# A change to a kernel

A Trainium2 kernel in raw Bass. Each change is traced through the code before it is run; then its result is given, and at the end why.

## The inputs

From the reference program:

~~~python
D_MODEL = 1024
BATCH = 1
SEQ = 512
DEPTH = 1
HG_HEADS = 4
HG_KDIM = 128
HG_VDIM = 128
HG_WIDTH = HG_HEADS * HG_KDIM
HG_CHUNK = 64
ATT_GROUPS = ((128, 1), (512, 4), (2048, 16))
ATT_HEADS_PER_GROUP = 4
ATT_HEAD_DIM = 128
N_ATT_HEADS = ATT_HEADS_PER_GROUP * len(ATT_GROUPS)
ATT_QKV_WIDTH = N_ATT_HEADS * ATT_HEAD_DIM
ATT_WIDTH = ATT_HEADS_PER_GROUP * ATT_HEAD_DIM
ATT_BLOCK = 128
ALIBI_MAX = 8.0
COL_WIDTHS = (HG_WIDTH, HG_WIDTH, HG_HEADS * HG_VDIM, HG_HEADS * HG_VDIM,
              ATT_QKV_WIDTH, ATT_QKV_WIDTH, ATT_QKV_WIDTH, D_MODEL, D_MODEL)
IN_COLS = sum(COL_WIDTHS)
D_FF = 2816
CONV_W = 3
N_MOD = 6
EPS = 1e-6
kernel_name = "hybrid_hgrn2_dilated_attn_convffn_adaln"
_drawn_inputs = setup_inputs
def setup_inputs(seed: int = 0) -> dict:
    key = jax.random.key(seed)
    ks = jax.random.split(key, 18)
    nrm = jax.random.normal
    f32 = jnp.float32
    D = D_MODEL
    return {
        "x": nrm(ks[0], (BATCH, SEQ, D), f32),
        "c": nrm(ks[1], (BATCH, D), f32),
        "w_ada": nrm(ks[2], (DEPTH, D, N_MOD * D), f32) * (0.5 * D ** -0.5),
        "b_ada": nrm(ks[3], (DEPTH, N_MOD * D), f32) * 0.01,
        "g_norm_mix": 1.0 + 0.02 * nrm(ks[4], (DEPTH, D), f32),
        "w_in": nrm(ks[5], (DEPTH, D, IN_COLS), f32) * D ** -0.5,
        "lb_logits": 0.1 * nrm(ks[6], (DEPTH + 1, HG_WIDTH), f32),
        "g_hg_norm": 1.0 + 0.02 * nrm(ks[7], (DEPTH, HG_HEADS, HG_VDIM), f32),
        "w_branch_a": nrm(ks[8], (DEPTH, HG_HEADS * HG_VDIM, D), f32) * (HG_HEADS * HG_VDIM) ** -0.5,
        "w_branch_b": nrm(ks[9], (DEPTH, ATT_WIDTH, D), f32) * ATT_WIDTH ** -0.5,
        "w_out": nrm(ks[10], (DEPTH, D, D), f32) * D ** -0.5,
        "g_norm_ffn": 1.0 + 0.02 * nrm(ks[11], (DEPTH, D), f32),
        "w_up": nrm(ks[12], (DEPTH, D, 2 * D_FF), f32) * D ** -0.5,
        "conv_w": nrm(ks[13], (DEPTH, CONV_W, D_FF), f32) * CONV_W ** -0.5,
        "conv_b": 0.01 * nrm(ks[14], (DEPTH, D_FF), f32),
        "w_down": nrm(ks[15], (DEPTH, D_FF, D), f32) * D_FF ** -0.5,
        "g_final": 1.0 + 0.02 * nrm(ks[16], (D,), f32),
    }
def setup_inputs(seed=0):
    import zlib
    import numpy as np
    out = dict(_drawn_inputs(seed))
    spreads = {}
    factors = {'b_ada': 3.143,
     'g_norm_mix': 4.412,
     'lb_logits': 8.0,
     'g_hg_norm': 7.074,
     'g_norm_ffn': 13.767,
     'conv_b': 39.059,
     'g_final': 8.287}
    for name, (base, spread) in spreads.items():
        noise = np.random.default_rng([zlib.crc32(name.encode()), seed]).standard_normal(out[name].shape)
        drawn = base * np.exp(spread * noise) if base else spread * noise
        out[name] = __import__('jax').numpy.asarray(drawn.astype(out[name].dtype))
    for name, factor in factors.items():
        out[name] = (out[name] * factor).astype(out[name].dtype)
    return out
~~~

## The kernel

This version passes the check below. Parts that the changes do not touch are left out, as marked.

~~~python
from contextlib import ExitStack
import numpy as np
import concourse.bass as bass
from concourse import mybir
F32 = mybir.dt.float32
F32R = mybir.dt.float32r
I8 = mybir.dt.int8
ALU = mybir.AluOpType
ACT = mybir.ActivationFunctionType
AX_X = mybir.AxisListType.X
P = 128
D = 1024
S = 512
KT = D // P
TT = S // P
# ... lines 16 to 23 left out
D_FF = 2816
FT = D_FF // P
EPS = 1e-6
# ... lines 27 to 37 left out
U_OUT = U_B + 2
U_UP = U_OUT + 4
# ... lines 40 to 66 left out
def plan_banks():
    uses, table, turn = [0] * 8, {}, {"gemm": 0, "small": 0, "start": 0, "fourth": 0, "turn": 0}
    def use(name, pool):
# ... lines 70 to 73 left out
        table[name] = (b, uses[b])
# ... lines 75 to 86 left out
    for u in range(U_UP):
        if u >= 2:
            for t in range(tiles_of(u)):
                use(("g", u, t), "gemm")
        for name in small_products(u):
            use(name, "small")
    for half in range(2):
# ... lines 94 to 100 stand in the diff
        table[("y", b // 2, b % 2)] = (b, uses[b])
    return table
def tiles_of(u):
    if U_PAIR <= u < U_HG:
        p, what = divmod(u - U_PAIR, 3)
        return 4 if what == 2 and pair(p)[2] == 1 else 2
    if U_HI <= u < U_PAIR or U_A <= u < U_UP:
# ... lines 108 to 146 left out
BANKS = plan_banks()
# ... lines 148 to 155 left out
def layer_kernel(nc, x, c, w_ada, b_ada, g_norm_mix, w_in, lb_logits, g_hg_norm, w_branch_a, w_branch_b, w_out,
                 g_norm_ffn, w_up, conv_w, conv_b, w_down, g_final, out):
    with ExitStack() as ctx:
# ... lines 159 to 161 left out
        raw = [at(f"w_raw{i}", 120 + 8 * i, [P, 2048]) for i in range(2)]
        whi = [at(f"w_hi{i}", 136 + 8 * i, [P, 2048], F32R) for i in range(2)]
        wlo = [at(f"w_lo{i}", 152 + 8 * i, [P, 2048], F32R) for i in range(2)]
# ... lines 165 to 167 left out
        h_hi = at("h_hi", 168, [P, KT, S], F32R)
        h_lo = at("h_lo", 184, [P, KT, S], F32R)
# ... lines 170 to 209 left out
        x1 = at("x1", 48, [P, TT, D])
        g1_row = at("g1_row", 72, [P, D])
        g2_row = at("g2_row", 112, [P, D])
        gf_row = at("gf_row", 108, [P, D])
# ... lines 214 to 217 left out
        conv = at("conv", 44, [P, 2, S])
        gelu = at("gelu", 116, [P, 2, S])
        xg = at("xg", 168, [P, TT, D])
        squares = at("squares", 184, [P, TT, D])
# ... lines 222 to 227 left out
        def small(name, cols, rows=P, dt=F32):
# ... lines 229 to 252 left out
        ssq = small("ssq", 12)
        ssp = small("ssp", 16)
        mean3 = small("mean3", 4)
        rstd = small("rstd", 12)
# ... lines 257 to 261 left out
        mhalf = small("mhalf", 4)
# ... lines 263 to 265 left out
        bank = [ctx.enter_context(nc.psum_tensor(f"bank{i}", [P, 512], F32)) for i in range(8)]
        def sem(name):
            return ctx.enter_context(nc.semaphore(name))
        full = [sem(f"bank_full{b}") for b in range(8)]
        free = [sem(f"bank_free{b}") for b in range(8)]
        raw_in = [sem(f"raw_in{i}") for i in range(2)]
        hi_done = sem("hi_done")
        share_in = [sem(f"share_in{j}") for j in range(KT // 2)]
        hi_share, lo_share = sem("hi_share"), sem("lo_share")
        lo_done = sem("lo_done")
# ... lines 276 to 286 left out
        gf_in = sem("gf_in")
# ... lines 288 to 294 left out
        sq_done = sem("sq_done")
        rstd_done = sem("rstd_done")
# ... lines 297 to 299 left out
        h2_lo_done = [[sem(f"h2_lo_{eng}_half{half}") for eng in ("dve", "pool")] for half in range(2)]
# ... lines 301 to 312 left out
        nmax_done, prob_done = sem("nmax_done"), sem("prob_done")
        pick_done = sem("pick_done")
        mdiff_done, wexp_done, crow_done = sem("mdiff_done"), sem("wexp_done"), sem("crow_done")
        ybfull_done, ybhi_done, yblo_done = sem("ybfull_done"), sem("ybhi_done"), sem("yblo_done")
        mfull_done, mhi_done, mlo_done = sem("mfull_done"), sem("mhi_done"), sem("mlo_done")
# ... lines 318 to 325 stand in the diff
            if n:
                eng.wait_ge(free[b], n)
            return bank[b]
        def filled(ins, name):
            ins.then_inc(full[BANKS[name][0]], 1)
        def ready(eng, name):
            b, n = BANKS[name]
            eng.wait_ge(full[b], n + 1)
            return bank[b]
        def release(ins, name):
            ins.then_inc(free[BANKS[name][0]], 1)
        def evacuated(eng, name):
            b, n = BANKS[name]
            eng.wait_ge(free[b], n + 1)
        def scaled_before(n):
            return START_ADA.index(n) * (KT - MOD_KTS)
        def h_part(k):
            return h_tmp[:, k % 4, :]
        HALF = [slice(0, S // 2), slice(S // 2, S)]
# ... lines 345 to 351 stand in the diff
            eng.wait_ge(h2_lo_done[half][h2_low_engine(half, k)], h2_low_count(half, k))
        def cols_of(w, c0):
            return w[0][:, bass.ds(c0, 256)].rearrange("(k p) c -> p k c", p=P)
        def unit_source(u):
            if u < U_PAIR:
# ... lines 357 to 369 left out
        out_tok = out[0].rearrange("(t p) d -> p t d", p=P)
        block = ctx.enter_context(nc.Block())
        @block.sync
        def _(sp):
            def rows(dst, r0, src, n):
                sp.dma_start(dst[r0:r0 + n, :], src).then_inc(vec_in, 16)
            def load_unit(u, src, slot):
                sp.wait_ge(hi_done, u - 1)
                sp.wait_ge(lo_done, u - 1)
                width = src.shape[2]
                sp.dma_start(raw[slot][:, :].rearrange("p (k c) -> p k c", c=width), src).then_inc(raw_in[slot], 16)
            sp.dma_start(c_rows[:, :], c.rearrange("b (k p) -> (b k) p", p=P)).then_inc(c_in, 16)
            for step, n in START:
                if step == "x":
                    for t in range(TT):
                        sp.dma_start(x_in[:, t, :], x_tok[:, t, :]).then_inc(x_in_s[t], 16)
# ... lines 386 to 393 left out
                if step == "ada":
                    sp.dma_start(ada[n][:, :, :], cols_of(w_ada, 256 * n)).then_inc(ada_in[n], 16)
                if step == "share":
                    for u in range(2):
                        sp.dma_start(raw[u][:, 512 * n:512 * n + 512].rearrange("p (k c) -> p k c", c=256),
                                     unit_source(u)[:, 2 * n:2 * n + 2, :]).then_inc(share_in[n], 16)
                if step == "unit":
                    sp.wait_ge(part_done, 5)
                    sp.dma_start(raw[2][:, :].rearrange("p (k c) -> p k c", c=256), unit_source(n)).then_inc(raw_in[0], 16)
            for u in range(U_UP):
                if u == U_B + 2:
                    ready(sp, ("g", U_B - 1, 3))
                    sp.wait_ge(yblo_done, HEADS)
                    sp.dma_start(x1[:, :, :], x_tok).then_inc(x_again, 16)
                    sp.dma_start(gf_row[:, :], g_final.rearrange("(a d) -> a d", a=1).broadcast_to([P, D])).then_inc(gf_in, 16)
                if u >= 3:
                    load_unit(u, unit_source(u), u % 2)
                if u == MOD_SLOT:
                    ready(sp, ("o", HEADS - 1))
                for n in MOD_UNITS.get(u, ()):
                    if n >= MOD_FIRST + 2:
                        sp.wait_ge(part_done, n - 1)
                    sp.dma_start(ada2[n % 2][:, :, :], cols_of(w_ada, 256 * n)).then_inc(ada2_in[n % 2], 16)
            with sp.Fori(0, FT // 2) as i:
                load_unit(2 * i + U_UP, cols_of(w_up, i * 256), 0)
                load_unit(2 * i + U_UP + 1, cols_of(w_up, i * 256 + D_FF), 1)
            def down_rows(i):
                return w_down[0][bass.ds(i * 256, 256), :].rearrange("(k p) c -> p k c", p=P)
            with sp.Fori(0, FT // 4) as i:
# ... lines 423 to 436 stand in the diff
            def link(ins):
                n_chain[0] += 1
                ins.then_inc(pchain, 1)
                pool.wait_ge(pchain, n_chain[0])
            def select(t, pattern, base, mult, op=ALU.is_ge, fill=0.0):
                link(pool.affine_select(out=t, in_=t, compare_op=op, fill=fill, base=base, pattern=pattern,
                                        channel_multiplier=mult))
            link(pool.memset(ident[:, :], 0.0))
            select(ident[:, :], [[-1, P]], 0, 1, ALU.not_equal, 1.0)
            link(pool.memset(ones[:, :], 1.0))
            link(pool.memset(mhalf[:, :], -0.5))
            pool.memset(epsc[:, :], EPS).then_inc(consts, 1)
            def inverse_root(first, n):
                cols = slice(first, first + n)
                link(pool.tensor_scalar(rstd[:, cols], ssq[:, cols], 1.0 / D, EPS, ALU.mult, ALU.add))
                pool.tensor_tensor(rstd[:, cols], rstd[:, cols], mhalf[:, 0:n], ALU.pow).then_inc(rstd_done, 1)
            def build_distances():
                link(pool.memset(diag[:, :], 1.0))
                select(diag[:, :].rearrange("p (a t) -> p a t", a=4), [[0, 4], [1, P]], 0, -1, ALU.is_equal)
                for dist, n in ((dist0, 2), (dist1, 1)):
                    link(pool.iota(dist[:, :], [[-1, n * P]], base=(n - 1) * P, channel_multiplier=1,
# ... lines 458 to 462 left out
            def build_masks(levels):
                for j in levels:
# ... lines 465 to 467 left out
                    link(pool.memset(masks[:, j, :], 1.0))
# ... lines 469 to 472 left out
            def low_h(k):
                pool.wait_ge(h_hi_done, k + 1)
                pool.tensor_tensor(h_lo[:, k, :], h_part(k), h_hi[:, k, :].bitcast(F32),
                                   ALU.subtract).then_inc(h_lo_done[1], 1)
            def low_h2(half, k):
                pool.wait_ge(h2_hi_done, half * KT + k + 1)
                pool.tensor_tensor(h_lo[:, k, HALF[half]], h2_part(half, k), h_hi[:, k, HALF[half]].bitcast(F32),
                                   ALU.subtract).then_inc(h2_lo_done[half][1], 1)
            def root2(t):
                pool.wait_ge(ssq_done, t + 1)
                pool.tensor_tensor(rstd[:, TT + t:TT + t + 1], ssq[:, TT + t:TT + t + 1], mhalf[:, 0:1],
# ... lines 484 to 491 stand in the diff
                    for k in range(MOD_KTS + 1, KT):
                        pool.wait_ge(scaled_done, scaled_before(n) + k - MOD_KTS + 1)
                        ins = pool.tensor_tensor(unit[:, MOD_KTS, :], unit[:, MOD_KTS, :], unit[:, k, :], ALU.add)
                        if k < KT - 1:
                            link(ins)
                    ins.then_inc(rest_done, 1)
                if step == "x":
                    pool.wait_ge(sq_done, TT)
                    inverse_root(0, TT)
                if step == "share":
                    for u in range(2):
                        cols = slice(512 * n, 512 * n + 512)
                        if n < KT // 2 - 1:
                            pool.wait_ge(hi_share, 2 * n + u + 1)
                        else:
                            pool.wait_ge(hi_done, u + 1)
                        pool.tensor_tensor(wlo[u][:, cols], raw[u][:, cols], whi[u][:, cols].bitcast(F32),
                                           ALU.subtract).then_inc(lo_share if n < KT // 2 - 1 else lo_done, 1)
                if step == "h":
                    low_h(2 * n + 1)
            low_part(2, 2)
            build_distances()
            for u, levels in ((3, (0,)), (4, (1, 2)), (5, (3, 4, 5))):
                low_part(u, u % 2)
                build_masks(levels)
            with pool.Fori(0, U_UP // 2 - 3) as i:
                low_part(2 * i + 6, 0)
                low_part(2 * i + 7, 1)
            low_part(U_UP, 0)
# ... lines 521 to 551 stand in the diff
                bufs = slot if bufs is None else bufs
                act.wait_ge(raw_in[slot], landed - 16)
                act.activation(whi[bufs][:, :], raw[bufs][:, :], ACT.Copy).then_inc(hi_done, 1)
            def unit_high(u):
                if u > U_DOWN + 1:
                    act.wait_ge(down_used, u - 1 - U_DOWN)
                elif u == 2:
                    act.wait_ge(part_done, 4)
                elif u > 2:
# ... lines 561 to 564 left out
            def first_h(j):
                act.wait_ge(mod1_done, j + 1)
                for k in (2 * j, 2 * j + 1):
# ... lines 568 to 570 left out
                    release(act.activation(h_part(k), b[:, :], ACT.Identity, scale=a1[:, k:k + 1],
                                           bias=mod[:, k:k + 1]), ("xT", 0, k))
                for k in (2 * j, 2 * j + 1):
                    evacuated(act, ("xT", 0, k))
                    act.activation(h_hi[:, k, :], h_part(k), ACT.Copy).then_inc(h_hi_done, 1)
# ... lines 576 to 578 left out
            for step, n in START:
# ... lines 580 to 584 left out
                if step == "x":
                    for t in range(TT):
                        act.wait_ge(x_in_s[t], 16)
                        act.activation(squares[:, t, :], x_in[:, t, :], ACT.Square,
                                       accum_out=ssq[:, t:t + 1]).then_inc(sq_done, 1)
                if step == "xn":
                    act.wait_ge(rstd_done, 1)
                    for t in range(TT // 2):
                        act.activation(xn_in[:, t, :], x_in[:, t, :], ACT.Copy, scale=rstd[:, t:t + 1]).then_inc(xn_done[0], 1)
                if step == "share":
# ... lines 595 to 598 left out
                    for u in range(2):
                        cols = slice(512 * n, 512 * n + 512)
                        act.activation(whi[u][:, cols], raw[u][:, cols],
                                       ACT.Copy).then_inc(hi_share if n < KT // 2 - 1 else hi_done, 1)
# ... lines 603 to 670 left out
            def softmax_exp(p):
                g, h0, _ = pair(p)
                for hh in range(2):
                    act.wait_ge(nmax_done, 2 * p + hh + 1)
                    at_ = 0
                    for q in range(TT):
                        n = sum(b[0] == q for b in blocks_of(p)) * P
                        col = (g * TT + q) * HEADS + h0 + hh
# ... lines 679 to 697 left out
            def evacuate(u):
# ... lines 699 to 709 left out
                elif U_PAIR <= u < U_HG:
# ... lines 711 to 719 left out
                elif U_HG <= u < U_GA:
# ... lines 721 to 730 left out
                elif U_GA <= u < U_A:
# ... lines 732 to 737 left out
                elif U_B <= u < U_OUT:
# ... lines 739 to 742 left out
                        act.wait_ge(mfull_done, f + 1)
                        act.activation(m_hi[:, f, :], sgb[:, f, :], ACT.Copy).then_inc(mhi_done, 1)
                elif u >= U_OUT:
                    v = u - U_OUT
                    for t in range(TT):
# ... lines 748 to 754 stand in the diff
                                       ACT.Square, accum_out=ssp[:, 4 * t + v:4 * t + v + 1]).then_inc(ssp_done, 1)
            def xn_again(t, cols):
                act.wait_ge(rstd_done, 2 + t)
                act.activation(xn_ffn[:, t, cols], x1[:, t, cols], ACT.Copy,
                               scale=rstd[:, TT + t:TT + t + 1]).then_inc(xn2_done[t], 1)
            def high_h2(half, k):
                j = k // 2
                b, n = BANKS["xT2", half, j]
                if k % 2:
                    evacuated(act, ("xT2", half, k // 2))
                else:
                    act.wait_ge(h2_tmp_done, half * KT // 2 + k // 2 + 1)
                act.activation(h_hi[:, k, HALF[half]], h2_part(half, k), ACT.Copy).then_inc(h2_hi_done, 1)
            for u in range(U_UP):
                if u >= 2:
# ... lines 770 to 815 stand in the diff
                return pe.matmul(o, lhsT, rhs, start=start, stop=stop, **kw)
            def transpose(o, i):
                return pe.transpose(o, i, ident[0:i.shape[0], 0:i.shape[0]])
            pe.wait_ge(consts, 1)
            pe.wait_ge(c_in, 16)
# ... lines 821 to 826 left out
            def modulation(b, col, n, sums):
                pe.wait_ge(part_done, n + 1)
                for t in range(2):
                    ins = mm(b[:, col + t:col + t + 1], sums[:, t * P:(t + 1) * P], ones[:, 0:1])
# ... lines 831 to 839 left out
            def unit_parts(u, slot, width):
                pe.wait_ge(lo_done, u + 1)
                return [w[slot][:, :].rearrange("p (k c) -> p k c", c=width) for w in (whi, wlo)]
            def three_passes(o, lhs, rhs, k, last_k, start=None, skip=False):
                for i, (a, bb) in enumerate(((0, 0), (0, 1), (1, 0))):
                    ins = mm(o, lhs[a], rhs[bb], start=(k == 0 and i == 0) if start is None else start and i == 0,
                             stop=k == last_k and i == 2, skip_group_check=skip)
# ... lines 847 to 851 left out
            def token_tile(o, parts, acts, tokens, kts=range(KT)):
                for k in kts:
                    if acts[0] is m_hi:
# ... lines 855 to 898 left out
            def scores(p):
                for hh in range(2):
                    for j in range(score_banks(p)):
# ... lines 902 to 906 left out
                        col = 0
# ... lines 908 to 911 left out
            def small(u):
# ... lines 913 to 947 left out
                if u == SLOT_O:
# ... lines 949 to 953 left out
                    for h in range(HEADS):
                        b = claim(pe, ("o", h))
                        for t in range(TT):
                            tok = slice(t * P, (t + 1) * P)
                            mm(b[:, tok], hv[:, t, h * P:(h + 1) * P], scT[:, h, tok], start=t == 0, stop=False,
                               skip_group_check=True)
# ... lines 960 to 970 left out
                for p in range(PAIRS):
# ... lines 972 to 986 left out
                    if u == s + 1:
                        for hh in range(2):
# ... lines 989 to 991 left out
                            for n in range(n_blocks):
                                j, col = block_bank(p, n)
# ... lines 994 to 996 left out
                    if u == s + 2:
# ... lines 998 to 1003 left out
                        for hh in range(2):
# ... lines 1005 to 1008 left out
                            for n, (q, k) in enumerate(blocks):
                                first = n == 0 or blocks[n - 1][0] != q
                                last = n == len(blocks) - 1 or blocks[n + 1][0] != q
# ... lines 1012 to 1014 left out
                if u in (SLOT_STAT, SLOT_STAT + 1):
                    name, src = (("mT", nmax), ("sT", ssum))[u - SLOT_STAT]
                    for g in range(NG):
                        b = claim(pe, (name, g))
                        for q in range(TT):
                            col = (g * TT + q) * HEADS
# ... lines 1021 to 1040 left out
                if u in MOD_UNITS:
                    b = claim(pe, ("mod2", u))
                    for i, n in enumerate(MOD_UNITS[u]):
                        ins = modulation(b, 2 * i, n, part2[n % 4])
                    filled(ins, ("mod2", u))
            def growing_products(j, u):
                if j < KT // 2 - 1:
                    pe.wait_ge(lo_share, 2 * j + u + 1)
                else:
                    pe.wait_ge(lo_done, u + 1)
                parts = [w[u][:, :].rearrange("p (k c) -> p k c", c=256) for w in (whi, wlo)]
                for t in range(2):
                    b = claim(pe, ("g", u, t)) if j == 0 else bank[BANKS["g", u, t][0]]
                    for k in (2 * j, 2 * j + 1):
                        if t == 0:
                            pe.wait_ge(h_lo_done[k % 2], k // 2 + 1)
                        ins = three_passes(b[:, :], [w[:, k, t * P:(t + 1) * P] for w in parts],
                                           [a[:, k, :] for a in (h_hi, h_lo)], k, KT - 1, skip=True)
# ... lines 1059 to 1076 left out
            for u in range(U_UP):
# ... lines 1078 to 1080 left out
            def two_banks(name):
                return [BANKS[f"{name}{t}"] for t in range(2)]
            def up_step(bks, parts, k, cols, last):
                for t, (bk, _) in enumerate(bks):
                    ins = three_passes(bank[bk][:, cols], [a[:, k, t * P:(t + 1) * P] for a in parts],
                                       [a[:, k, cols] for a in (h_hi, h_lo)], k, KT - 1, skip=True)
                    if k == KT - 1 and last:
                        ins.then_inc(full[bk], 1)
            def up_tiles(name, half, i):
                parts = unit_parts(2 * i + U_UP + half, half, 256)
                for bk, n in two_banks(name):
# ... lines 1092 to 1097 stand in the diff
            for half in range(2):
                for k in range(KT):
                    h2_low_wait(pe, half, k)
# ... lines 1101 to 1110 stand in the diff
                pe.wait_ge(alo_done, 2 * i + 2)
                for t in range(TT):
                    tok = slice(t * P, (t + 1) * P)
                    for half in range(2):
                        if i == 0:
                            claim(pe, ("y", t, half))
                        for kk in range(2):
                            k = 2 * i + kk
                            ins = three_passes(bank[2 * t + half][:, :], [a[:, k, tok] for a in (act_hi, act_lo)],
                                               [w[:, kk, half * 512:half * 512 + 512] for w in parts], k, FT - 1)
                        if i == FT // 2 - 1:
                            filled(ins, ("y", t, half))
                if i < FT // 2 - 1:
                    ins.then_inc(down_used, 1)
        @block.vector
        def _(dve):
            n_chain = [0]
            def link(ins):
                n_chain[0] += 1
                ins.then_inc(dchain, 1)
                dve.wait_ge(dchain, n_chain[0])
            tt, ts, stt = dve.tensor_tensor, dve.tensor_scalar, dve.scalar_tensor_tensor
# ... lines 1133 to 1138 left out
            def partial_sums(unit, sums, kts=KT, rest=0):
                for k in range(kts):
                    dst = sums if k % 2 == 0 else unit[:, 1, :]
                    sc = csilu[:, k:k + 1]
                    if k >= 2:
                        dve.wait_ge(part_chain[k % 2], n_part[k % 2])
                        ins = stt(dst, unit[:, k, :], sc, dst, ALU.mult, ALU.add)
                    else:
                        ins = ts(dst, unit[:, k, :], sc, None, ALU.mult)
# ... lines 1148 to 1151 left out
                ins = tt(sums, sums, unit[:, 1, :], ALU.add)
                if rest:
                    link(ins)
                    dve.wait_ge(rest_done, rest)
                    ins = tt(sums, sums, unit[:, kts, :], ALU.add)
                ins.then_inc(part_done, 1)
            def low_h(k):
                dve.wait_ge(h_hi_done, k + 1)
                tt(h_lo[:, k, :], h_part(k), h_hi[:, k, :].bitcast(F32), ALU.subtract).then_inc(h_lo_done[k % 2], 1)
            def low_h2(half, k):
                dve.wait_ge(h2_hi_done, half * KT + k + 1)
                tt(h_lo[:, k, HALF[half]], h2_part(half, k), h_hi[:, k, HALF[half]].bitcast(F32),
                   ALU.subtract).then_inc(h2_lo_done[half][0], 1)
            for j in range(KT // 2):
                for i in range(2):
# ... lines 1167 to 1173 left out
                    elif i == 0:
                        dve.wait_ge(rstd_done, 1)
                        for t in range(TT // 2, TT):
                            dve.wait_ge(x_in_s[t], 16)
                            ts(xn_in[:, t, :], x_in[:, t, :], rstd[:, t:t + 1], None, ALU.mult).then_inc(xn_done[1], 1)
                if j == 0:
# ... lines 1180 to 1182 left out
                    tt(lbd[:, :], vec[:, LB:LB + 4], vec[:, LB + 4:LB + 8], ALU.subtract).then_inc(lbd_done, 1)
                b = ready(dve, ("mod1", j))
                cols, scales = slice(2 * j, 2 * j + 2), slice(KT + 2 * j, KT + 2 * j + 2)
# ... lines 1186 to 1203 left out
            def small_results(u):
# ... lines 1205 to 1211 left out
                if u - 1 in MOD_UNITS:
                    units = MOD_UNITS[u - 1]
                    b = ready(dve, ("mod2", u - 1))
                    cols = slice(2 * units[0], 2 * units[-1] + 2)
                    release(tt(mod[:, cols], b[:, 0:2 * len(units)], vec[:, cols], ALU.add), ("mod2", u - 1))
                if u == max(MOD_UNITS) + 1:
# ... lines 1218 to 1221 left out
                    ts(gp[:, 8:16], mod[:, 40:48], 1.0, None, ALU.add).then_inc(gp_done, 1)
# ... lines 1223 to 1230 left out
                if u == SLOT_KDT:
# ... lines 1232 to 1235 left out
                    tt(dc, pc[:, :, CHUNK - 1:CHUNK].broadcast_to([P, HEADS * NCHUNK, CHUNK]), pc, ALU.subtract).then_inc(kdif_done, 1)
# ... lines 1237 to 1291 left out
            def level_factors(j):
# ... lines 1293 to 1300 left out
                tt(v["d"][:, :, 0, :], total, v["p"][:, :, 0, :], ALU.subtract).then_inc(d1_done, 1)
# ... lines 1302 to 1304 left out
                tt(v["p"][:, :, 1, :], v["p"][:, :, 1, :], total, ALU.add).then_inc(p_done, 1)
            def states(chunks):
                for c in chunks:
# ... lines 1308 to 1312 left out
                    else:
                        src = st_a[:, c - 1, :] if c < 5 else st_b[:, c - 5, :]
                        for h in range(HEADS):
                            cols = slice(h * P, (h + 1) * P)
# ... lines 1317 to 1320 left out
            def softmax_max(p):
# ... lines 1322 to 1324 left out
                for hh in range(2):
# ... lines 1326 to 1351 left out
                    cols = slice(g * TT * HEADS + h0 + hh, (g + 1) * TT * HEADS, HEADS)
                    ts(nmax[:, cols], mx[:, 4 * hh:4 * hh + 4], -SCALE, None, ALU.mult).then_inc(nmax_done, 1)
            def group_weights():
# ... lines 1355 to 1372 left out
                tt(wg_lo[:, :, :], m_row[:, :, :], wg_hi[:, :, :].bitcast(F32), ALU.subtract).then_inc(crow_done, 1)
            def merge_groups(h):
# ... lines 1375 to 1380 left out
                tt(og[:, 0, h, :], og[:, 0, h, :], og[:, 2, h, :], ALU.add).then_inc(ybfull_done, 1)
                dve.wait_ge(ybhi_done, h + 1)
                tt(yb_lo[:, h, :], og[:, 0, h, :], yb_hi[:, h, :].bitcast(F32), ALU.subtract).then_inc(yblo_done, 1)
            def evacuate(u):
# ... lines 1385 to 1390 left out
                elif u < U_HI:
                    for t in range(2):
# ... lines 1393 to 1395 left out
                        ts(hk[:, h, :], hp[:, h, :], -1.0, 1.0, ALU.mult, ALU.add).then_inc(f_done, 1)
# ... lines 1397 to 1420 left out
                elif u < U_GA:
# ... lines 1422 to 1428 left out
                    for t in range(2):
                        h = 2 * (u - U_HG) + t
                        dve.wait_ge(yahi_done, h + 1)
                        tt(ya_lo[:, h, :], yh[:, h, :], ya_hi[:, h, :].bitcast(F32), ALU.subtract).then_inc(yalo_done, 1)
# ... lines 1433 to 1441 left out
                elif U_B <= u < U_OUT:
                    for t in range(4):
# ... lines 1444 to 1447 left out
                        tt(sgb[:, f, :], sgb[:, f, :], sga[:, f, :], ALU.add).then_inc(mfull_done, 1)
                        dve.wait_ge(mhi_done, f + 1)
                        tt(m_lo[:, f, :], sgb[:, f, :], m_hi[:, f, :].bitcast(F32), ALU.subtract).then_inc(mlo_done, 1)
                elif u >= U_OUT:
# ... lines 1452 to 1455 left out
                    if u == U_UP - 1:
                        last_tiles()
                    else:
                        for t in range(TT):
                            residual(u, t)
            def residual(u, t):
                cols = slice(256 * (u - U_OUT), 256 * (u - U_OUT) + 256)
                b = ready(dve, ("g", u, t))
                link(tt(b[:, 0:256], b[:, 0:256], g1_row[:, cols], ALU.mult))
                release(tt(x1[:, t, cols], x1[:, t, cols], b[:, 0:256], ALU.add), ("g", u, t))
            def mean_square(t):
                dve.wait_ge(ssp_done, 3 * TT + t + 1)
                stt(ssq[:, TT + t:TT + t + 1], ssp[:, 4 * t + 3:4 * t + 4], 1.0 / D, mean3[:, t:t + 1], ALU.mult,
                    ALU.add).then_inc(ssq_done, 1)
            def xn_again(t, cols):
                dve.wait_ge(rstd_done, 2 + t)
                ts(xn_ffn[:, t, cols], x1[:, t, cols], rstd[:, TT + t:TT + t + 1], None, ALU.mult).then_inc(xn2_done[t], 1)
            def last_tiles():
                u = U_UP - 1
                dve.wait_ge(ssp_done, 3 * TT)
                link(dve.tensor_reduce(mean3[:, :], ssp[:, :].rearrange("p (t v) -> p t v", v=4)[:, :, 0:3], AX_X, ALU.add))
                link(ts(mean3[:, :], mean3[:, :], 1.0 / D, EPS, ALU.mult, ALU.add))
                residual(u, 0)
                residual(u, 1)
                mean_square(0)
                mean_square(1)
                xn_again(1, slice(0, D))
                residual(u, 2)
                mean_square(2)
# ... lines 1485 to 1509 stand in the diff
                for n in MOD_UNITS.get(u, ()):
                    dve.wait_ge(ada2_in[n % 2], 16 * ((n - MOD_FIRST) // 2 + 1))
                    if n >= MOD_FIRST + 4:
                        ready(dve, ("mod2", max(v for v in MOD_UNITS if MOD_UNITS[v][0] <= n - 4)))
                    partial_sums(ada2[n % 2], part2[n % 4][:, :])
                evacuate(u)
                if u == SLOT_SS + 1:
                    for h in range(HEADS):
                        dve.wait_ge(rs_done, h + 1)
                        stt(yh[:, h, :], o_sb[:, h, :], vec[:, G_HG + h:G_HG + h + 1], o_rs[:, h, :], ALU.mult, ALU.mult)
            CW = convc[:, :]
# ... lines 1521 to 1533 stand in the diff
                    dve.wait_ge(gelu_done, 2 * i + t + 1)
                    tt(gelu[:, t, :], gelu[:, t, :], bank[bk][:, :], ALU.mult).then_inc(free[bk], 1)
                for t in range(2):
                    dve.wait_ge(ahi_done, 2 * i + t + 1)
                    hi = act_hi[:, bass.ds(2 * i + t, 1), :].rearrange("p a s -> p (a s)")
                    lo = act_lo[:, bass.ds(2 * i + t, 1), :].rearrange("p a s -> p (a s)")
                    tt(lo, gelu[:, t, :], hi.bitcast(F32), ALU.subtract).then_inc(alo_done, 1)
# ... lines 1541 to 1557 stand in the diff
_OUT = ((1, 512, 1024), "float32")
def kernel(**inputs):
    import concourse.bacc as _bacc
    from concourse.bass_utils import run_bass_kernel_spmd as _run
    nc = _bacc.Bacc("TRN2", target_bir_lowering=False, num_devices=1)
# ... lines 1563 to 1572 left out
~~~

## The check

Each version is built for the chip and then run in the instruction-level simulator with its race detector on. The run must end, and the outputs must be finite and agree with the reference within bounds. A version can fail by a data race, a semaphore race, a deadlock, NaN or inf, wrong values, a read of memory that it has not written, or a refusal by the build. The simulator fills memory that was never written with NaN and refuses most reads of bytes that still belong to an earlier tile.

## Change 1, to the kernel above

~~~diff
--- before.py
+++ after.py
@@ -94,7 +94,8 @@
         for j in range(KT // 2):
             use(("xT2", half, j), "turn")
     base = list(uses)
-    for i, name in enumerate(("gate0", "gate1", "val0", "val1")):
+    last = table["g", U_UP - 1, 3][0]
+    for name, i in zip(("gate0", "gate1", "val0", "val1"), [b for b in range(3) if b != last] + [last, 3]):
         table[name] = (i, base[i])
         uses[i] += FT // 2
     for b in range(8):
@@ -318,8 +319,9 @@
         gp_done = sem("gp_done")
         conv0_done, tap_done, gelu_done, ahi_done, alo_done = (
             sem("conv0_done"), sem("tap_done"), sem("gelu_done"), sem("ahi_done"), sem("alo_done"))
-        xg_done, xg_last = sem("xg_done"), sem("xg_last")
-        y_last = [sem("y_last_tile_2"), sem("y_last_half_0"), sem("y_last_half_1")]
+        xg_done = sem("xg_done")
+        mean_last = sem("mean_last")
+        y_last = [sem(f"y_tile{t}_half{half}") for t in (TT - 2, TT - 1) for half in range(2)]
         x2_done, y_done, out_done = sem("x2_done"), sem("y_done"), sem("out_done")
         def claim(eng, name):
             b, n = BANKS[name]
@@ -345,7 +347,7 @@
         def h2_part(half, k):
             return h_tmp2[k // 2 % 2][:, k % 2, HALF[half]]
         def h2_low_engine(half, k):
-            return 1 if k % 2 and (half, k) != (1, 1) else 0
+            return k % 2
         def h2_low_count(half, k):
             return sum(h2_low_engine(half, j) == h2_low_engine(half, k) for j in range(k + 1))
         def h2_low_wait(eng, half, k):
@@ -423,14 +425,14 @@
                 load_unit(2 * i + U_DOWN, down_rows(2 * i), 0)
                 load_unit(2 * i + U_DOWN + 1, down_rows(2 * i + 1), 1)
             load_unit(N_UNITS - 1, down_rows(FT // 2 - 1), 0)
-            pieces = [(t, slice(0, D)) for t in range(TT - 1)] + [(TT - 1, slice(512 * i, 512 * i + 512)) for i in range(2)]
-            for i, (t, cols) in enumerate(pieces):
-                if t < TT - 2:
-                    sp.wait_ge(y_done, t + 1)
-                else:
-                    sp.wait_ge(y_last[i - (TT - 2)], 1)
+            for t in range(TT - 2):
+                sp.wait_ge(y_done, t + 1)
+                sp.dma_start(out_tok[:, t, :], x1[:, t, :]).then_inc(out_done, 16)
+            for t, half in ((TT - 2, 1), (TT - 1, 0), (TT - 1, 1), (TT - 2, 0)):
+                cols = slice(512 * half, 512 * half + 512)
+                sp.wait_ge(y_last[2 * (t - TT + 2) + half], 1)
                 sp.dma_start(out_tok[:, t, cols], x1[:, t, cols]).then_inc(out_done, 16)
-            sp.wait_ge(out_done, 16 * (TT + 1))
+            sp.wait_ge(out_done, 16 * (TT + 2))
         @block.gpsimd
         def _(pool):
             n_chain = [0]
@@ -484,8 +486,11 @@
                                    ALU.pow).then_inc(rstd_done, 1)
             def low_part(u, slot):
                 pool.wait_ge(hi_done, u + 1)
-                pool.tensor_tensor(wlo[slot][:, :], raw[slot][:, :], whi[slot][:, :].bitcast(F32),
-                                   ALU.subtract).then_inc(lo_done, 1)
+                for i in range(4):
+                    cols = slice(512 * i, 512 * i + 512)
+                    ins = pool.tensor_tensor(wlo[slot][:, cols], raw[slot][:, cols], whi[slot][:, cols].bitcast(F32),
+                                             ALU.subtract)
+                ins.then_inc(lo_done, 1)
             for step, n in START:
                 if step == "ada":
                     unit = ada[n]
@@ -521,31 +526,34 @@
             for t in range(TT - 1):
                 root2(t)
             low_h2(0, 1)
-            low_h2(0, 3)
             root2(TT - 1)
-            low_h2(0, 5)
-            low_h2(0, 7)
-            pool.wait_ge(hi_done, U_UP + 2)
-            for i in range(4):
-                cols = slice(512 * i, 512 * i + 512)
-                ins = pool.tensor_tensor(wlo[1][:, cols], raw[1][:, cols], whi[1][:, cols].bitcast(F32), ALU.subtract)
-            ins.then_inc(lo_done, 1)
             for k in range(3, KT, 2):
+                low_h2(0, k)
+            for k in range(1, KT, 2):
                 low_h2(1, k)
+            low_part(U_UP + 1, 1)
             with pool.Fori(0, (N_UNITS - U_UP) // 2 - 1) as i:
                 low_part(2 * i + U_UP + 2, 0)
                 low_part(2 * i + U_UP + 3, 1)
             low_part(N_UNITS - 1, 0)
-            for t in range(TT):
-                if t < TT - 2:
-                    if t == 0:
-                        pool.wait_ge(gf_in, 16)
-                    pool.wait_ge(x2_done, 2 * t + 2)
-                    pool.tensor_tensor(xg[:, t, :], x1[:, t, :], gf_row[:, :], ALU.mult).then_inc(xg_done, 1)
+            pool.wait_ge(gf_in, 16)
+            def final_weight(t, cols):
+                pool.wait_ge(x2_done, 2 * t + (2 if cols.stop == D else 1))
+                pool.tensor_tensor(xg[:, t, cols], x1[:, t, cols], gf_row[:, cols], ALU.mult).then_inc(xg_done, 1)
+            def last_root(t):
+                col = 2 * TT + t
+                pool.wait_ge(mean_last, t - (TT - 2) + 1)
+                pool.tensor_tensor(rstd[:, col:col + 1], ssq[:, col:col + 1], mhalf[:, 0:1], ALU.pow).then_inc(rstd_done, 1)
+            for t in range(TT - 2):
+                final_weight(t, slice(0, D))
                 pool.wait_ge(sq_done, TT + 2 * t + 2)
                 col = 2 * TT + t
                 link(pool.tensor_tensor(ssq[:, col:col + 1], ssp[:, 2 * t:2 * t + 1], ssp[:, 2 * t + 1:2 * t + 2], ALU.add))
                 inverse_root(col, 1)
+            final_weight(TT - 2, slice(512, D))
+            last_root(TT - 2)
+            final_weight(TT - 1, slice(0, 512))
+            last_root(TT - 1)
         @block.scalar
         def _(act):
             def high_part(slot, landed, bufs=None):
@@ -748,7 +756,7 @@
                         if u == U_UP - 1 and t == 2:
                             xn_again(0, slice(0, D))
                         if u == U_UP - 1 and t == TT - 1:
-                            for k in range(KT // 2):
+                            for k in range(2):
                                 high_h2(0, k)
                         evacuated(act, ("g", u, t))
                         act.activation(xn_ffn[:, t, 256 * v:256 * v + 256], x1[:, t, 256 * v:256 * v + 256],
@@ -770,46 +778,55 @@
                     unit_high(u + 1)
                 small_results(u)
                 evacuate(u)
-            for k in range(KT // 2, KT):
+            for k in range(2, 6):
                 high_h2(0, k)
             xn_again(TT - 1, slice(512, D))
+            for k in range(6, KT):
+                high_h2(0, k)
             high_part(1, 8 * (U_UP + 2))
             for k in range(KT):
                 high_h2(1, k)
             CW = convc[:, :]
             with act.Fori(0, FT // 2) as i:
                 for t in range(2):
-                    act.wait_ge(full[t], BANKS[f"gate{t}"][1] + 1 + i)
-                    act.activation(conv[:, t, :], bank[t][:, :], ACT.Identity,
+                    bk, n = BANKS[f"gate{t}"]
+                    act.wait_ge(full[bk], i + (n + 1))
+                    act.activation(conv[:, t, :], bank[bk][:, :], ACT.Identity,
                                    scale=CW[:, bass.ds(2 * i + (2 * FT + t), 1)],
                                    bias=CW[:, bass.ds(2 * i + (3 * FT + t), 1)]).then_inc(conv0_done, 1)
                 high_part(0, 8 * (U_UP + 4) + 16 * i)
                 for t in range(2):
-                    act.wait_ge(free[t], BANKS[f"gate{t}"][1] + 1 + i)
+                    bk, n = BANKS[f"gate{t}"]
+                    act.wait_ge(free[bk], i + (n + 1))
                     act.activation(gelu[:, t, :], conv[:, t, :], ACT.Gelu_apprx_tanh).then_inc(gelu_done, 1)
                 for t in range(2):
-                    act.wait_ge(free[2 + t], BANKS[f"val{t}"][1] + 1 + i)
+                    bk, n = BANKS[f"val{t}"]
+                    act.wait_ge(free[bk], i + (n + 1))
                     act.activation(act_hi[:, bass.ds(2 * i + t, 1), :].rearrange("p a s -> p (a s)"), gelu[:, t, :],
                                    ACT.Copy).then_inc(ahi_done, 1)
                 high_part(1, 8 * (U_UP + 4) + 16 * i)
             for u in range(U_DOWN + 2, N_UNITS):
                 unit_high(u)
             def scaled_out(t, cols, landed):
-                act.wait_ge(rstd_done, 2 + TT + t)
+                act.wait_ge(xg_done, t + 1)
                 act.activation(x1[:, t, cols], xg[:, t, cols], ACT.Copy,
                                scale=rstd[:, 2 * TT + t:2 * TT + t + 1]).then_inc(landed, 1)
+            def square(t, half):
+                act.wait_ge(x2_done, 2 * t + half + 1)
+                cols = slice(512 * half, 512 * half + 512)
+                act.activation(squares[:, t, cols], x1[:, t, cols], ACT.Square,
+                               accum_out=ssp[:, 2 * t + half:2 * t + half + 1]).then_inc(sq_done, 1)
             for t in range(TT):
-                for half in range(2):
-                    act.wait_ge(x2_done, 2 * t + half + 1)
-                    cols = slice(512 * half, 512 * half + 512)
-                    act.activation(squares[:, t, cols], x1[:, t, cols], ACT.Square,
-                                   accum_out=ssp[:, 2 * t + half:2 * t + half + 1]).then_inc(sq_done, 1)
+                square(t, 0)
+                if t == TT - 1:
+                    act.wait_ge(rstd_done, 2 + TT + t - 1)
+                    scaled_out(t - 1, slice(512, D), y_last[1])
+                square(t, 1)
                 if 0 < t < TT - 1:
-                    act.wait_ge(xg_done, t)
+                    act.wait_ge(rstd_done, 2 + TT + t - 1)
                     scaled_out(t - 1, slice(0, D), y_done)
-            act.wait_ge(xg_last, 1)
-            for half in range(2):
-                scaled_out(TT - 1, slice(512 * half, 512 * half + 512), y_last[half + 1])
+            act.wait_ge(rstd_done, 2 + TT + TT)
+            scaled_out(TT - 1, slice(0, 512), y_last[2])
         @block.tensor
         def _(pe):
             def mm(o, lhsT, rhs, start=True, stop=True, **kw):
@@ -1092,6 +1109,22 @@
                     pe.wait_ge(free[bk], i + n)
                 for k in range(KT):
                     up_step(two_banks(name), parts, k, slice(0, S), True)
+            def first_values():
+                hi, lo = (w[1][:, :].rearrange("p (k c) -> p k c", c=256) for w in (whi, wlo))
+                pe.wait_ge(hi_done, U_UP + 2)
+                for bk, n in two_banks("val"):
+                    pe.wait_ge(free[bk], n)
+                for k in range(KT):
+                    for t, (bk, _) in enumerate(two_banks("val")):
+                        for a in (h_hi, h_lo):
+                            mm(bank[bk][:, :], hi[:, k, t * P:(t + 1) * P], a[:, k, :], k == 0 and a is h_hi, False,
+                               skip_group_check=True)
+                pe.wait_ge(lo_done, U_UP + 2)
+                for t, (bk, _) in enumerate(two_banks("val")):
+                    for k in range(KT):
+                        ins = mm(bank[bk][:, :], lo[:, k, t * P:(t + 1) * P], h_hi[:, k, :], False, k == KT - 1,
+                                 skip_group_check=True)
+                    ins.then_inc(full[bk], 1)
             parts = unit_parts(U_UP, 0, 256)
             for bk, n in two_banks("gate"):
                 pe.wait_ge(free[bk], n)
@@ -1101,10 +1134,10 @@
                     up_step(two_banks("gate"), parts, k, HALF[half], half == 1)
                     if half == 0 and k == 5:
                         turned(1)
+            first_values()
             with pe.Fori(0, FT // 2 - 1) as i:
-                up_tiles("val", 1, i)
                 up_tiles("gate", 0, i + 1)
-            up_tiles("val", 1, FT // 2 - 1)
+                up_tiles("val", 1, i + 1)
             for i in range(FT // 2):
                 u = U_DOWN + i
                 parts = unit_parts(u, u % 2, 1024)
@@ -1485,25 +1518,22 @@
                 for k in range(2):
                     make_h2(0, k)
                 low_h2(0, 0)
-                xn_again(2, slice(0, D))
+                residual(u, TT - 1)
                 for k in range(2, 4):
                     make_h2(0, k)
+                mean_square(TT - 1)
                 low_h2(0, 2)
-                residual(u, TT - 1)
+                xn_again(2, slice(0, D))
                 for k in range(4, 6):
                     make_h2(0, k)
-                mean_square(TT - 1)
                 low_h2(0, 4)
+                xn_again(TT - 1, slice(0, 512))
                 for k in range(6, KT):
                     make_h2(0, k)
                 low_h2(0, 6)
-                xn_again(TT - 1, slice(0, 512))
                 for k in range(KT):
                     make_h2(1, k)
-                    if k == 1:
-                        low_h2(1, 0)
-                        low_h2(1, 1)
-                    elif k % 2:
+                    if k % 2:
                         low_h2(1, k - 1)
             for u in range(U_UP):
                 small_results(u)
@@ -1521,13 +1551,14 @@
             with dve.Fori(0, FT // 2) as i:
                 for t in range(2):
                     dve.wait_ge(conv0_done, 2 * i + t + 1)
+                    bk = BANKS[f"gate{t}"][0]
                     tt_ = conv[:, t, 1:S]
-                    stt(tt_, bank[t][:, 0:S - 1], CW[:, bass.ds(2 * i + (FT + t), 1)], tt_, ALU.mult,
+                    stt(tt_, bank[bk][:, 0:S - 1], CW[:, bass.ds(2 * i + (FT + t), 1)], tt_, ALU.mult,
                         ALU.add).then_inc(tap_done, 1)
                     dve.wait_ge(tap_done, 2 * i + t + 1)
                     tt_ = conv[:, t, 2:S]
-                    stt(tt_, bank[t][:, 0:S - 2], CW[:, bass.ds(2 * i + t, 1)], tt_, ALU.mult,
-                        ALU.add).then_inc(free[t], 1)
+                    stt(tt_, bank[bk][:, 0:S - 2], CW[:, bass.ds(2 * i + t, 1)], tt_, ALU.mult,
+                        ALU.add).then_inc(free[bk], 1)
                 for t in range(2):
                     bk, n = BANKS[f"val{t}"]
                     dve.wait_ge(full[bk], i + (n + 1))
@@ -1541,17 +1572,29 @@
             dve.wait_ge(gf_in, 16)
             for i in range(2):
                 evacuated(dve, ("row", 1, i))
+            def mean(t):
+                col = 2 * TT + t
+                dve.wait_ge(sq_done, TT + 2 * t + 1)
+                link(ts(ssq[:, col:col + 1], ssp[:, 2 * t:2 * t + 1], 1.0 / D, EPS, ALU.mult, ALU.add))
+                dve.wait_ge(sq_done, TT + 2 * t + 2)
+                stt(ssq[:, col:col + 1], ssp[:, 2 * t + 1:2 * t + 2], 1.0 / D, ssq[:, col:col + 1], ALU.mult,
+                    ALU.add).then_inc(mean_last, 1)
             for t in range(TT):
                 for half in range(2):
                     cols = slice(512 * half, 512 * half + 512)
                     b = ready(dve, ("y", t, half))
-                    link(tt(gelu[:, half, :], b[:, :], g2_row[:, cols], ALU.mult))
-                    tt(x1[:, t, cols], x1[:, t, cols], gelu[:, half, :], ALU.add).then_inc(x2_done, 1)
+                    link(tt(b[:, :], b[:, :], g2_row[:, cols], ALU.mult))
+                    tt(x1[:, t, cols], x1[:, t, cols], b[:, :], ALU.add).then_inc(x2_done, 1)
+                    if t == TT - 1 and not half:
+                        mean(TT - 2)
+            t, cols = TT - 1, slice(512, D)
+            mean(t)
             dve.wait_ge(x2_done, 2 * TT)
-            tt(xg[:, TT - 1, :], x1[:, TT - 1, :], gf_row[:, :], ALU.mult).then_inc(xg_last, 1)
-            t = TT - 2
-            dve.wait_ge(rstd_done, 2 + TT + t)
-            stt(x1[:, t, :], x1[:, t, :], rstd[:, 2 * TT + t:2 * TT + t + 1], gf_row[:, :], ALU.mult,
+            dve.wait_ge(rstd_done, 2 + TT + t + 1)
+            stt(x1[:, t, cols], x1[:, t, cols], rstd[:, 2 * TT + t:2 * TT + t + 1], gf_row[:, cols], ALU.mult,
+                ALU.mult).then_inc(y_last[3], 1)
+            t, cols = TT - 2, slice(0, 512)
+            stt(x1[:, t, cols], x1[:, t, cols], rstd[:, 2 * TT + t:2 * TT + t + 1], gf_row[:, cols], ALU.mult,
                 ALU.mult).then_inc(y_last[0], 1)
 _INS = ["x", "c", "w_ada", "b_ada", "g_norm_mix", "w_in", "lb_logits", "g_hg_norm", "w_branch_a", "w_branch_b",
         "w_out", "g_norm_ffn", "w_up", "conv_w", "conv_b", "w_down", "g_final"]
~~~

### Trace

1. Inventory of the diff, in order.
   - `plan_banks`: gate0, gate1, val0 and val1 take banks from a list built around `last`, the bank of `("g", U_UP - 1, 3)`.
   - Semaphores: `xg_last` goes; `mean_last` and a four-entry `y_last` come.
   - `h2_low_engine`: odd k always goes to gpsimd.
   - Sync tail: tiles 0 and 1 are stored whole, tiles 2 and 3 in halves; the `out_done` total changes.
   - gpsimd: `low_part` runs in four pieces, the h2 order changes, and the tail gains `final_weight` and `last_root`.
   - scalar: `high_h2` is spread out, banks are looked up, and the tail gets `square` and new waits on `rstd_done` and `xg_done`.
   - tensor: `first_values`; the gate/val loop is rotated.
   - vector: order in `last_tiles`, bank lookup, `mean`, an in-place PSUM product, a new tail.

2. Banks. The list is `[b for b in range(3) if b != last] + [last, 3]`. With `last` = 1 the pairs are gate0 0, gate1 2, val0 1, val1 3. With `last` = 3 or more they are 0, 1, 2, last, since zip stops at four names. The banks are distinct in every case. `base[i]` is read before `uses[i] += FT // 2`, and every user now takes `bk, n` from `BANKS`. Whether `last` is a "gemm" bank below 4 is in left-out lines; distinctness does not need it.

3. Rotated products. Old order: gate 0, val 0, gate 1, val 1, and so on. New: gate 0, `first_values()`, then `up_tiles("gate", 0, i + 1)` and `up_tiles("val", 1, i + 1)`. For i = 0 this is gate 1, val 1; the last trip, i = 9, is gate 10, val 10. FT // 2 is 11, so all eleven are covered. In `first_values` the start flag is set only at k = 0 with `h_hi`, once per bank; each bank holds one group and later products add. The low weights are read after `lo_done` reaches U_UP + 2. Each val bank gets one `full` increment after its last product, and matmuls complete in program order. `h_lo` was waited on for every half and k by `h2_low_wait` in the gate loop. This holds.

4. Four-piece `low_part`. Only the last piece carries `lo_done`. Could an earlier piece still be running? Each Q7 core works its own 16 partitions and takes the next instruction only after finishing its share, and the increment comes after all eight cores are done. The pieces are disjoint and read nothing the others write, so the last completion covers them.

5. Reordered h2 section. Could it cycle?
   - gpsimd: root2(0), root2(1), root2(2), low_h2(0,1), root2(3), low_h2(0,3), and on.
   - root2(3) needs the fourth `ssq_done`, from `mean_square(TT - 1)`. That needs scalar's Square of tile 3, which follows `high_h2(0,0)` and `high_h2(0,1)`, and the release from `residual(u, TT - 1)`.
   - Vector issues make_h2(0,0), make_h2(0,1), low_h2(0,0), residual, make_h2(0,2), make_h2(0,3), mean_square. Nothing printed there needs root2(3). `xn_again(TT - 1)` comes later, after low_h2(0,4), which needs only `high_h2(0,4)`; scalar issues that before its own `xn_again`.

   The body of `make_h2` is left out, so its slot waits are not judged. In half 1, gpsimd takes k = 1, 3, 5, 7 while vector takes the even ones after each odd make. No cycle is visible.

6. Output stores. `y_last` indices: (2,0) is 0, (2,1) is 1, (3,0) is 2, (3,1) is 3. Sync waits on index `2 * (t - TT + 2) + half`, in the order 1, 2, 3, 0. Producers: scalar increments 1 and 2, vector 3 then 0. Stores number 2 + 4 = 6, and the total is 16 * 6. The counts agree.

7. `xg_done` and `mean_last`. `final_weight` runs for tile 0, tile 1, tile 2's upper half and tile 3's lower half, so `xg_done` reaches 1, 2, 3, 4; `scaled_out` waits t + 1. The `x2_done` waits are 2, 4, 6 and 7, the seventh being tile 3 half 0. `mean(2)` then `mean(3)` bring `mean_last` to 1 and 2, matching `t - (TT - 2) + 1`. `tt(b, b, g2_row)` has one PSUM input, writes fp32, and is linked before the add. These are legal.

8. `rstd_done`, counted by hand with TT = 4. In the printed lines the increments come from gpsimd only.
   - `inverse_root(0, TT)` at START step "x": 1.
   - `root2(0)` to `root2(3)`, one each: 5.
   - Tail, `inverse_root(col, 1)` for t = 0 and 1: 6, 7.
   - `last_root(2)`: 8. `last_root(3)`: 9.

   The final value is 9. The waits in the scalar tail are `2 + TT + t - 1`: 6 at t = 1, 7 at t = 2, 8 at t = 3, matching tiles 0, 1, 2. Then `act.wait_ge(rstd_done, 2 + TT + TT)` asks for 10. In vector, `dve.wait_ge(rstd_done, 2 + TT + t + 1)` with t = 3 also asks for 10.

9. Could a left-out line supply a tenth increment? The old code waited `2 + TT + t`, that is 9 for tile 3, and its gpsimd loop made 1 + 4 + 4 = 9. Waits of 2 + t for root2(t) and 6 for the first final root fit this numbering exactly; a hidden increment earlier would have let old readers of `rstd` go ahead of the root. "x" loads all four tiles and `sq_done` is expected at TT afterwards, so that step runs once. The new gpsimd tail, fully printed, gives four. So 10 is never reached.

10. What follows from it. gpsimd finishes after `last_root(3)`. Scalar stops before `scaled_out(TT - 1, slice(0, 512), y_last[2])`. Vector stops before the `stt` that increments `y_last[3]`, and so also before `y_last[0]`. Sync stores tiles 0 and 1 and the piece (2,1), then waits for `y_last[2]` for ever.

11. A race before that point? Scalar's overwrite of x1 tile 2's upper half follows `xg_done` 3 and its own Square of those bytes, and `rstd_done` 8 orders the scale. The Square of tile 3's upper half is ordered by `x2_done` 8. The reads in `mean` wait for `sq_done` 9 and 10, then 11 and 12. Nothing found there is unordered.

12. Weighing. The two waits for 10 on a semaphore that ends at 9 hang the kernel on every schedule. The other regions closed on printed lines, apart from hidden slot waits in `make_h2`. The forecast is a hang at the tail, with scalar, vector and sync left waiting.

Verdict before the run: it deadlocks (chance of passing: 4 in 100).

### Result

The version deadlocked.

~~~text
DeadlockException: Deadlock detected!
simulate(): machine quiescent with 7 timeline(s) still parked — deadlock:
  The program has branches, so an instruction said to be still to come may never run.
  Core 0: DVE is stuck at I-7248 (TensorScalarPtr, kernel.py:1594): rstd_done (Sem160) is 9 and must be >= 10. Everything found on this core that adds to it has run; PL I-683 (TensorTensor, kernel.py:546) is the last in program order.
  Core 0: ACT is stuck at I-1399 (EventSemaphore, just before kernel.py:812): rstd_done (Sem160) is 9 and must be >= 10. Everything found on this core that adds to it has run; PL I-683 (TensorTensor, kernel.py:546) is the last in program order.
  Core 0: PE is stuck at I-7258 (EventSemaphore, just after kernel.py:833): barrier_Pool_Activation_PE_DVE_SP_release (Sem97) is 0 and must be >= 1. PL I-7265 (EventSemaphore) would add 4, but comes 1 instruction after I-7264, where PL is stuck.
  Core 0: SP is stuck at I-416 (DMACopy, kernel.py:434): y_tile3_half0 (Sem218) is 0 and must be >= 1. ACT I-1400 (Activation, kernel.py:812) would add 1, but comes 1 instruction after I-1399, where ACT is stuck.
  Core 0: PL is stuck at I-7264 (EventSemaphore, just after kernel.py:546): barrier_Pool_Activation_PE_DVE_SP_gather (Sem96) is 1 and must be >= 4. SP I-7261 (Drain, just after kernel.py:434) would add 1, but comes 4 instructions after I-416, where SP is stuck; 2 more instructions would add to it.
~~~

## Trying a fix

Steps 8 to 10 found it. DVE at kernel.py:1594 and ACT at kernel.py:812 need `rstd_done` >= 10; it stays at 9 after PL I-683, `last_root(TT - 1)`. Each wait must ask for 9. SP and the barrier timelines merely follow; no other printed `rstd_done` wait is off.

~~~diff
--- before.py
+++ after.py
@@ -826,5 +826,5 @@
                     act.wait_ge(rstd_done, 2 + TT + t - 1)
                     scaled_out(t - 1, slice(0, D), y_done)
-            act.wait_ge(rstd_done, 2 + TT + TT)
+            act.wait_ge(rstd_done, 2 + TT + TT - 1)
             scaled_out(TT - 1, slice(0, 512), y_last[2])
         @block.tensor
@@ -1591,5 +1591,5 @@
             mean(t)
             dve.wait_ge(x2_done, 2 * TT)
-            dve.wait_ge(rstd_done, 2 + TT + t + 1)
+            dve.wait_ge(rstd_done, 2 + TT + t)
             stt(x1[:, t, cols], x1[:, t, cols], rstd[:, 2 * TT + t:2 * TT + t + 1], gf_row[:, cols], ALU.mult,
                 ALU.mult).then_inc(y_last[3], 1)
~~~

Count 9 is the increment of `last_root(TT - 1)`, so both tile 3 readers still wait for their own root, and tile 2's root at 8 is older. That root follows `mean(TT - 1)`, hence `sq_done` 12, so the Squares precede the overwrites of `x1`. All four `y_last` entries then rise, and six stores complete. Wrong values or a race in the tail, hidden until now, remain possible but seem unlikely. Chance of passing: 91 in 100.

The patched version passed the check.

The run confirms that, with both waits at 9, every engine finishes and the outputs agree with the reference; the patched version was not run on a chip. It cures the fault: each reader waits for exactly its own root. It adds no order, gives up nothing of the change and leaves no other printed place to mend. Neither hunk was run alone, though by the code either wait left at 10 still withholds a store.

## Why change 1 failed

A `wait_ge` above the sum of a semaphore's increments is never met, whatever the schedule; the rule follows from the counting in the code. Before the change both readers used the form `2 + TT + t`: scalar asked for 9 for tile 3, the last root, and vector asked for 8 for tile 2, the root before it.

A chip would hang too (not run); the Trainium skill's page on debugging hangs lists unsatisfiable semaphore waits as a cause.

The trace in hindsight. The forecast of a deadlock was right. Step 8 decided it, and step 10 correctly named `y_last[2]` as the place where sync stops.

Step 9 had to argue about left-out lines, from the old final wait; the message settles that doubt, since nothing more was found that adds to the semaphore. Step 2 left the value of `last` open, and step 5 left the slot waits of `make_h2` unjudged. The failing run reached the tail, so no hang arose there, and the patched version passed without touching either.

To carry over. When a change rewrites a counted semaphore's producers or its wait formulas, add up every increment to the final total and evaluate each wait at its last index: here the total was 9 and two hand-written expressions gave 10.
